# Rescheduling of the PEER fill, gather and sum steps, first expert weights rounded on ScalarE, and TensorE warm-up transposes around the layer start

A Trainium2 kernel in raw Bass, reviewed for correctness before it was run.

## The reference

~~~python
import math
import jax, jax.numpy as jnp
from jax import lax
import numpy as np
D_MODEL = 1024
BATCH = 1
SEQ = 256
DEPTH = 2
CHUNK = 64
Q_BLOCK = 128
HEAD_DIM = 64
EPS = 1e-6
ROPE_THETA = 500000.0
ROPE_DIMS = HEAD_DIM // 4
A_HEADS = 4
A_VDIM = 2 * HEAD_DIM
B_HEADS = 8
B_LEFT_CHUNKS = 8
B_BAND = (B_LEFT_CHUNKS + 1) * CHUNK
REL_CLIP = 128
C_HEADS = 8
BRANCH_WIDTH = 512
N_BRANCH = 3
PEER_HEADS = 8
N_KEYS = 128
N_EXPERTS = N_KEYS * N_KEYS
PEER_QDIM = 256
PEER_HALF = PEER_QDIM // 2
PEER_TOPK = 16
PEER_TOKEN_BLOCK = 128
A_QK_W = A_HEADS * 2 * HEAD_DIM
A_V_W = A_HEADS * A_VDIM
B_W = B_HEADS * HEAD_DIM
C_W = C_HEADS * HEAD_DIM
GATE_W = N_BRANCH * D_MODEL
SPLIT_SIZES = (A_QK_W, A_QK_W, A_V_W, B_W, B_W, B_W, C_W, C_W, C_W, GATE_W)
SPLIT_POINTS = tuple(int(v) for v in np.cumsum(SPLIT_SIZES)[:-1])
IN_COLS = sum(SPLIT_SIZES)
kernel_name = 'hybrid_diff_band_stickbreak_peer'
def rms_norm(x, g):
    xf = x.astype(jnp.float32)
    y = xf * lax.rsqrt(jnp.mean(xf * xf, axis=-1, keepdims=True) + EPS)
    return (y * g.astype(jnp.float32)).astype(x.dtype)
def rope_tables(seq):
    inv = 1.0 / (ROPE_THETA ** (jnp.arange(0, ROPE_DIMS, 2, dtype=jnp.float32) / ROPE_DIMS))
    ang = jnp.arange(seq, dtype=jnp.float32)[:, None] * inv[None, :]
    return jnp.cos(ang), jnp.sin(ang)
def apply_partial_rope(x, cos, sin):
    half = ROPE_DIMS // 2
    x1, x2, xp = x[..., :half], x[..., half:ROPE_DIMS], x[..., ROPE_DIMS:]
    c = cos.astype(x.dtype)
    s = sin.astype(x.dtype)
    return jnp.concatenate([x1 * c - x2 * s, x2 * c + x1 * s, xp], axis=-1)
def diff_attention(q, k, v, lam, subln_g, lam_init):
    B, H, _, S, d = q.shape
    nb = S // Q_BLOCK
    qb = jnp.moveaxis(q.reshape(B, H, 2, nb, Q_BLOCK, d), 3, 0)
    key_chunk = jnp.arange(S) // CHUNK
    scale = d ** -0.5
    def one_block(args):
        qblk, i = args
        s = jnp.einsum('bhcqd,bhckd->bhcqk', qblk, k).astype(jnp.float32) * scale
        q_chunk = (i * Q_BLOCK + jnp.arange(Q_BLOCK)) // CHUNK
        mask = key_chunk[None, :] <= q_chunk[:, None]
        s = jnp.where(mask, s, -jnp.inf)
        p = jax.nn.softmax(s, axis=-1)
        w = p[:, :, 0] - lam * p[:, :, 1]
        return jnp.einsum('bhqk,bhkv->bhqv', w.astype(v.dtype), v)
    o = lax.map(one_block, (qb, jnp.arange(nb)))
    o = jnp.moveaxis(o, 0, 2).reshape(B, H, S, v.shape[-1])
    return rms_norm(o, subln_g) * (1.0 - lam_init)
def chunk_band_attention(q, k, v, rel_bias):
    B, H, S, d = q.shape
    nc = S // CHUNK
    qc = q.reshape(B, H, nc, CHUNK, d)
    def band(t):
        tc = t.reshape(B, H, nc, CHUNK, d)
        tp = jnp.pad(tc, ((0, 0), (0, 0), (B_LEFT_CHUNKS, 0), (0, 0), (0, 0)))
        return jnp.concatenate([tp[:, :, j:j + nc] for j in range(B_LEFT_CHUNKS + 1)], axis=3)
    kb, vb = band(k), band(v)
    s = jnp.einsum('bhcqd,bhckd->bhcqk', qc, kb).astype(jnp.float32) * (d ** -0.5)
    qi = jnp.arange(CHUNK)[:, None]
    m = jnp.arange(B_BAND)[None, :]
    dist = qi + B_LEFT_CHUNKS * CHUNK - m
    rel_idx = jnp.clip(dist, -REL_CLIP, REL_CLIP) + REL_CLIP
    bias = rel_bias[:, rel_idx].astype(jnp.float32)
    valid = (jnp.arange(nc)[:, None] + (jnp.arange(B_BAND) // CHUNK)[None, :] - B_LEFT_CHUNKS) >= 0
    s = jnp.where(valid[None, None, :, None, :], s + bias[None, :, None], -jnp.inf)
    p = jax.nn.softmax(s, axis=-1)
    o = jnp.einsum('bhcqk,bhckd->bhcqd', p.astype(vb.dtype), vb)
    return o.reshape(B, H, S, d)
def stick_breaking_attention(q, k, v):
    B, H, S, d = q.shape
    nb = S // Q_BLOCK
    qb = jnp.moveaxis(q.reshape(B, H, nb, Q_BLOCK, d), 2, 0)
    key_pos = jnp.arange(S)
    scale = d ** -0.5
    def one_block(args):
        qblk, i = args
        z = jnp.einsum('bhqd,bhkd->bhqk', qblk, k).astype(jnp.float32) * scale
        q_pos = i * Q_BLOCK + jnp.arange(Q_BLOCK)
        strict = key_pos[None, :] < q_pos[:, None]
        log_keep = jnp.where(strict, jax.nn.log_sigmoid(-z), 0.0)
        later = lax.cumsum(log_keep, axis=3, reverse=True) - log_keep
        a = jnp.where(strict, jnp.exp(jax.nn.log_sigmoid(z) + later), 0.0)
        return jnp.einsum('bhqk,bhkd->bhqd', a.astype(v.dtype), v)
    o = lax.map(one_block, (qb, jnp.arange(nb)))
    return jnp.moveaxis(o, 0, 2).reshape(B, H, S, d)
def peer(xn, wq, subkeys, u, v):
    B, S, D = xn.shape
    T = B * S
    xt = xn.reshape(T, D)
    q = (xt @ wq).reshape(T, PEER_HEADS, 2, PEER_HALF)
    s = jnp.einsum('thpc,phnc->thpn', q, subkeys).astype(jnp.float32)
    top_s, top_i = lax.top_k(s, PEER_TOPK)
    cand_s = top_s[:, :, 0, :, None] + top_s[:, :, 1, None, :]
    cand_i = top_i[:, :, 0, :, None] * N_KEYS + top_i[:, :, 1, None, :]
    best_s, best_pos = lax.top_k(cand_s.reshape(T, PEER_HEADS, PEER_TOPK * PEER_TOPK), PEER_TOPK)
    expert = jnp.take_along_axis(cand_i.reshape(T, PEER_HEADS, PEER_TOPK * PEER_TOPK), best_pos, axis=-1)
    g = jax.nn.softmax(best_s, axis=-1)
    nb = T // PEER_TOKEN_BLOCK
    def one_block(args):
        xb, eb, gb = args
        ub = u[eb]
        hid = jax.nn.gelu(jnp.einsum('td,thkd->thk', xb, ub), approximate=False)
        vb = v[eb]
        return jnp.einsum('thk,thkd->td', (gb * hid).astype(vb.dtype), vb)
    out = lax.map(one_block, (xt.reshape(nb, PEER_TOKEN_BLOCK, D),
                              expert.reshape(nb, PEER_TOKEN_BLOCK, PEER_HEADS, PEER_TOPK),
                              g.reshape(nb, PEER_TOKEN_BLOCK, PEER_HEADS, PEER_TOPK)))
    return out.reshape(B, S, D)
def setup_inputs(seed: int = 0) -> dict:
    key = jax.random.key(seed)
    ks = jax.random.split(key, 20)
    nrm = lambda k, shape, sc: jax.random.normal(k, shape, jnp.float32) * sc
    gain = lambda k, shape: 1.0 + 0.02 * jax.random.normal(k, shape, jnp.float32)
    return {
        'x': nrm(ks[0], (BATCH, SEQ, D_MODEL), 1.0),
        'norm1_g': gain(ks[1], (DEPTH, D_MODEL)),
        'w_in': nrm(ks[2], (DEPTH, D_MODEL, IN_COLS), D_MODEL ** -0.5),
        'a_qnorm_g': gain(ks[3], (DEPTH, HEAD_DIM)),
        'a_knorm_g': gain(ks[4], (DEPTH, HEAD_DIM)),
        'lam_q1': nrm(ks[5], (DEPTH, HEAD_DIM), 0.1),
        'lam_k1': nrm(ks[6], (DEPTH, HEAD_DIM), 0.1),
        'lam_q2': nrm(ks[7], (DEPTH, HEAD_DIM), 0.1),
        'lam_k2': nrm(ks[8], (DEPTH, HEAD_DIM), 0.1),
        'a_subln_g': gain(ks[9], (DEPTH, A_VDIM)),
        'b_qnorm_g': gain(ks[10], (DEPTH, HEAD_DIM)),
        'b_knorm_g': gain(ks[11], (DEPTH, HEAD_DIM)),
        'b_rel_bias': nrm(ks[12], (DEPTH, B_HEADS, 2 * REL_CLIP + 1), 0.1),
        'w_branch': nrm(ks[13], (DEPTH, N_BRANCH, BRANCH_WIDTH, D_MODEL), BRANCH_WIDTH ** -0.5),
        'w_out': nrm(ks[14], (DEPTH, D_MODEL, D_MODEL), D_MODEL ** -0.5),
        'norm2_g': gain(ks[15], (DEPTH, D_MODEL)),
        'peer_wq': nrm(ks[16], (DEPTH, D_MODEL, PEER_HEADS * PEER_QDIM), D_MODEL ** -0.5),
        'peer_subkeys': nrm(ks[17], (DEPTH, 2, PEER_HEADS, N_KEYS, PEER_HALF), PEER_HALF ** -0.5),
        'peer_u': nrm(ks[18], (DEPTH, N_EXPERTS, D_MODEL), D_MODEL ** -0.5),
        'peer_v': nrm(ks[19], (DEPTH, N_EXPERTS, D_MODEL), PEER_HEADS ** -0.5),
    }
def reference(x, norm1_g, w_in, a_qnorm_g, a_knorm_g, lam_q1, lam_k1, lam_q2, lam_k2,
              a_subln_g, b_qnorm_g, b_knorm_g, b_rel_bias, w_branch, w_out, norm2_g,
              peer_wq, peer_subkeys, peer_u, peer_v):
    B, S, D = x.shape
    cos, sin = rope_tables(S)
    for layer in range(DEPTH):
        lam_init = 0.8 - 0.6 * math.exp(-0.3 * layer)
        h = rms_norm(x, norm1_g[layer])
        proj = h @ w_in[layer]
        (aq, ak, av, bq, bk, bv, cq, ck, cv, gl) = jnp.split(proj, SPLIT_POINTS, axis=-1)
        aq = jnp.transpose(aq.reshape(B, S, A_HEADS, 2, HEAD_DIM), (0, 2, 3, 1, 4))
        ak = jnp.transpose(ak.reshape(B, S, A_HEADS, 2, HEAD_DIM), (0, 2, 3, 1, 4))
        av = jnp.transpose(av.reshape(B, S, A_HEADS, A_VDIM), (0, 2, 1, 3))
        aq = apply_partial_rope(rms_norm(aq, a_qnorm_g[layer]), cos, sin)
        ak = apply_partial_rope(rms_norm(ak, a_knorm_g[layer]), cos, sin)
        lam = (jnp.exp(jnp.sum(lam_q1[layer].astype(jnp.float32) * lam_k1[layer].astype(jnp.float32)))
               - jnp.exp(jnp.sum(lam_q2[layer].astype(jnp.float32) * lam_k2[layer].astype(jnp.float32)))
               + lam_init)
        ya = diff_attention(aq, ak, av, lam, a_subln_g[layer], lam_init)
        ya = jnp.transpose(ya, (0, 2, 1, 3)).reshape(B, S, A_V_W)
        to_heads = lambda t, nh: jnp.transpose(t.reshape(B, S, nh, HEAD_DIM), (0, 2, 1, 3))
        bq = rms_norm(to_heads(bq, B_HEADS), b_qnorm_g[layer])
        bk = rms_norm(to_heads(bk, B_HEADS), b_knorm_g[layer])
        yb = chunk_band_attention(bq, bk, to_heads(bv, B_HEADS), b_rel_bias[layer])
        yb = jnp.transpose(yb, (0, 2, 1, 3)).reshape(B, S, B_W)
        yc = stick_breaking_attention(to_heads(cq, C_HEADS), to_heads(ck, C_HEADS), to_heads(cv, C_HEADS))
        yc = jnp.transpose(yc, (0, 2, 1, 3)).reshape(B, S, C_W)
        branches = jnp.stack([ya, yb, yc], axis=2)
        up = jnp.einsum('bsnw,nwd->bsnd', branches, w_branch[layer])
        gates = jax.nn.sigmoid(gl.reshape(B, S, N_BRANCH, D).astype(jnp.float32)).astype(up.dtype)
        merged = jnp.sum(gates * up, axis=2)
        x = x + merged @ w_out[layer]
        h2 = rms_norm(x, norm2_g[layer])
        x = x + peer(h2, peer_wq[layer], peer_subkeys[layer], peer_u[layer], peer_v[layer])
    return x
_drawn_inputs = setup_inputs
def setup_inputs(seed=0):
    import zlib
    import numpy as np
    out = dict(_drawn_inputs(seed))
    spreads = {}
    factors = {'b_qnorm_g': 4.161, 'b_knorm_g': 4.197}
    for name, (base, spread) in spreads.items():
        noise = np.random.default_rng([zlib.crc32(name.encode()), seed]).standard_normal(out[name].shape)
        drawn = base * np.exp(spread * noise) if base else spread * noise
        out[name] = __import__('jax').numpy.asarray(drawn.astype(out[name].dtype))
    for name, factor in factors.items():
        out[name] = (out[name] * factor).astype(out[name].dtype)
    return out
~~~

## The kernel before

This version passed the check below.

Parts that the change does not touch are left out, as marked.

~~~python
import math
from contextlib import ExitStack
import numpy as np
import concourse.bass as bass
from concourse import mybir
D, T, LAYERS = 1024, 256, 2
P = 128
TT = T // P
KC = D // P
HD = 64
A_HEADS, B_HEADS, C_HEADS = 4, 8, 8
PEER_HEADS, KEYS, TOPK = 8, 128, 16
REL = 128
SLOTS, SLOT = 4, 1024
N_QKV, N_GATE, N_BR, N_OUT, N_WQ = 36, 24, 12, 8, 16
N_STREAM = N_QKV + N_GATE + N_BR + N_OUT + N_WQ
PAIRS = KEYS // 2
EARLY = 24
FILL = PAIRS - EARLY
N_EARLY = 2 * EARLY
N_LAYER = N_STREAM + 4 * PAIRS
N_U = N_EARLY + 2 * FILL
N_POOL = N_U + SLOTS
N_DVE = N_LAYER - N_POOL
SPARSE = 32
DENSE = T - SPARSE
PARTS = P // SPARSE
GROUPS = DENSE // 4
RING = 4 * SPARSE // 32 - 1
GATHERS = 2 * SPARSE
FILL_DOTS = (8, 12, 16, 19, 23, 27, 31, 35, 37, 38)
STEPS = list(FILL_DOTS)
STEPS += [FILL + 2 + i for i in range(SPARSE - len(STEPS))]
FIRST_SUM = STEPS[-1] + 3 - FILL
STEPS += [FILL + FIRST_SUM + i for i in range(SPARSE)]
LAST_SUM = STEPS[-1] - FILL
DOUBLED = [(u * (GROUPS - FILL + 1)) // (FILL - 4) for u in range(FILL)]
def groups_of(pair):
    extra = min(DOUBLED[pair], GROUPS - FILL + 1)
    two = pair and extra > min(DOUBLED[pair - 1], GROUPS - FILL + 1)
    last = pair + extra
    return [(e, n) for e, n in (((0, last - 1), (1, last)) if two else ((1, last),)) if n < GROUPS]
PAIR_OF = {n: pair for pair in range(FILL) for _, n in groups_of(pair)}
BUILT = [4 * sum(1 for n in PAIR_OF if PAIR_OF[n] <= pair) for pair in range(FILL)]
ROUNDS = N_LAYER // SLOTS
N_USED = 27 + 18 + 6 + 6
UP_ORDER = (2, 0, 1)
BLOCKS = (6, 7, 0, 1, 3, 4, 8, 2, 5)
STEP_SLOTS = (2, 1) * 8
STEP_FROM = [sum(STEP_SLOTS[:i]) for i in range(17)]
EPS = 1e-6
SCALE = HD ** -0.5
NEG = -1e30
C_N1, C_N2, C_SUB, C_LAMI, C_OML, C_COS, C_SIN = 0, 8, 16, 17, 18, 19, 35
C_GAIN, C_LAM = 51, 307
C_HEAD = 563
N_PAR = 567
TOK, VV, QKT, GATE, YT, MRG, BIAS, SCR = 0, 6144, 9216, 15360, 21504, 24576, 26624, 28672
ROPE, LAMW, PAR, MASKS = MRG, MRG + 256, SCR + 3072, SCR + 3072 + 608
SRING, PTR, YSQ, YAN, UPT = 0, 1536, 2560, 3584, 4608
PQT, SSB, CAND, EQ, TOPV, TOPI, TOPF, BV, BEST_D = (
# ... lines 62 to 67 left out
class Count:
    def __init__(self):
        self.n = 0
    def one(self, ins):
        self.n += 1
def pool_v(pair, e):
    return N_U + 2 * pair + e
def dve_v(pair, e):
    return N_STREAM + 2 * (pair - 2) + e
def build(nc, x_in, stream, w_u, w_v, subk, params, bias_in, u_rows, gain_rows, out):
    F = mybir.dt.float32
    FR = mybir.dt.float32r
    U32 = mybir.dt.uint32
    BF = mybir.dt.bfloat16
    ALU = mybir.AluOpType
    ACT = mybir.ActivationFunctionType
    AX = mybir.AxisListType
    ctx = ExitStack()
    with ctx:
        def sb(name, shape, dt=F):
            return ctx.enter_context(nc.sbuf_tensor(name, shape, dt))
        def sem(name):
            return ctx.enter_context(nc.semaphore(name))
        def overlay(*tensors):
            with ExitStack() as region:
                return [region.enter_context(nc.sbuf_tensor(n, shape, dt)) for n, shape, dt in tensors]
# ... lines 94 to 125 left out
        ps = ctx.enter_context(nc.psum_tensor("ps", [P, 8, 512], F))
# ... lines 127 to 172 left out
        G = view(0, KEYS, DENSE)
# ... lines 174 to 205 left out
        constants = sem("constants")
        x_ready = [Signal(sem(f"x_ready{n}"), 16) for n in range(4)]
        v_part = Signal(sem("v_part"), 3)
        v_lows = Signal(sem("v_lows"), 4)
        outT_ready = Signal(sem("outT_ready"), 4)
        outT_mm = Signal(sem("outT_mm"), 4)
        xs_loaded = Signal(sem("xs_loaded"), 16 * PARTS)
        gain_loaded = Signal(sem("gain_loaded"), 16)
        rows_known = Signal(sem("rows_known"), 1)
        gathered = [Signal(sem(f"gathered{b}"), 16 * len(range(b, GATHERS, RING))) for b in range(RING)]
        g_taken = Signal(sem("g_taken"), GATHERS)
        hid_gelu = Signal(sem("hid_gelu"), 1)
        wgt_hi = Signal(sem("wgt_hi"), PAIRS - 2)
        sums_moved = Signal(sem("sums_moved"), PARTS - 1)
        diag_ready = Signal(sem("diag_ready"), 1)
        spread_mm = Signal(sem("spread_mm"), 1)
        spread_ready = Signal(sem("spread_ready"), 1)
        renormed = Signal(sem("renormed"), 4)
        squared = Signal(sem("squared"), 4)
        rstd_ready = Signal(sem("rstd_ready"), 4)
        normT_mm = Signal(sem("normT_mm"), 8)
        gained = Signal(sem("gained"), 8)
        hT_hi_ready = Signal(sem("hT_hi_ready"), 12)
        hT_ready = Signal(sem("hT_ready"), 12)
        qkv_mm = Signal(sem("qkv_mm"), 18)
# ... lines 231 to 333 left out
        def _(sp):
# ... lines 335 to 377 left out
            for n in range(4):
                sp.wait_ge(x_ready[n].sem, x_ready[n].at(LAYERS, 16))
                sp.dma_start(out[:, n % 2, (n // 2) * 512:(n // 2 + 1) * 512], x_tile(n)).then_inc(stored, 16)
            sp.wait_ge(stored, 64)
        @block.gpsimd
        def _(pool):
# ... lines 384 to 400 left out
            with pool.Fori(0, LAYERS) as layer:
                for n in range(4):
                    pool.wait_ge(x_ready[n].sem, x_ready[n].at(layer, 16))
                pool.sem_inc(seen_pool, 1)
                def inverse_root(dst, src, count, wait_for, n, ready):
                    pool.wait_ge(wait_for.sem, wait_for.at(layer, n))
                    pool.sem_inc(seen_pool, 1)
                    own.one(nc.gpsimd.tensor_scalar(dst, src, 1.0 / count, EPS, ALU.mult, ALU.add).then_inc(pool_chain, 1))
                    pool.wait_ge(pool_chain, own.n)
                    nc.gpsimd.tensor_tensor(dst, dst, half_neg[:, 0:dst.shape[-1]], ALU.pow
# ... lines 411 to 436 left out
                def gather(q):
                    table, s = (u_rows, q) if q < SPARSE else (w_v.rearrange("l p k n -> (l p k) n"), q - SPARSE)
                    if q >= RING:
                        pool.wait_ge(g_taken.sem, g_taken.at(layer, q - RING + 1))
                        pool.sem_inc(seen_pool, 1)
                    nc.gpsimd.indirect_dma_start(
                        out=ring[q % RING], out_offset=None, in_=table,
                        in_offset=bass.IndirectOffsetOnAxis(ap=row_of[:, s:s + 1], axis=0)
                        ).then_inc(gathered[q % RING].sem, 16)
                with pool.Fori(0, N_EARLY // SLOTS) as r:
                    for i in range(SLOTS):
                        pool.wait_ge(hi_ready.sem, hi_ready.at(layer, r * SLOTS + (N_STREAM + i + 1)))
                        pool.sem_inc(seen_pool, 1)
                        nc.gpsimd.tensor_tensor(w_lo[:, i, :], raw[:, i, :], w_hi[:, i, :].bitcast(F), ALU.subtract
                                                ).then_inc(early_ready.sem, 1)
                asked = RING
                for pair in range(FILL):
                    for e in range(2):
                        n = N_EARLY + 2 * pair + e
                        split_e(n, n % SLOTS)
                    if pair == 4:
                        pool.wait_ge(rows_known.sem, rows_known.at(layer, 1))
                        pool.sem_inc(seen_pool, 1)
                        for q in range(RING):
                            gather(q)
                    while pair > 4 and asked < GATHERS and STEPS[asked - RING] + 2 <= pair:
                        gather(asked)
                        asked += 1
                for pair in range(PAIRS):
                    if pair < 2:
                        for e in range(2):
                            split_e(N_U + 2 * pair + e, 2 * pair + e)
                    while pair and asked < GATHERS and STEPS[asked - RING] + 2 <= FILL + pair:
                        gather(asked)
                        asked += 1
                pool.wait_ge(pool_chain, own.n)
                pool.sem_clear(pool_chain)
                own.n = 0
        @block.tensor
        def _(pe):
# ... lines 477 to 479 left out
            def product(out_, left, right, start, stop, group=False):
                mm(out_, left[0], right[0], start=start, stop=False, skip_group_check=group)
                mm(out_, left[0], right[1], start=False, stop=False, skip_group_check=group)
                return mm(out_, left[1], right[0], start=False, stop=stop, skip_group_check=group)
            def wide_product(bank, weights, kcs):
                for kc in kcs:
                    left = [w[:, kc * P:(kc + 1) * P] for w in weights]
# ... lines 487 to 490 left out
                return last
            pe.wait_ge(constants, 1)
            def transposes(dst, src, count):
                for q in range(count):
                    last = nc.tensor.transpose(dst[:, q * P:(q + 1) * P], src[:, q * P:(q + 1) * P], ident[:])
                return last
            def norm_transposes(done, tiles):
                for n in tiles:
                    done(n)
                    transposes(ps[:, n, :], x_tile(n), 4).then_inc(normT_mm.sem, 1)
            def x_there(n, layer=0):
                pe.wait_ge(x_ready[n].sem, x_ready[n].at(layer, 16))
            norm_transposes(x_there, (0, 1))
            for layer in range(LAYERS):
                def spread():
                    pe.wait_ge(masks_ready.sem, masks_ready.at(layer, 1))
                    pe.wait_ge(diag_ready.sem, diag_ready.at(layer, 1))
                    mm(ps[:, 0, 0:T], ones, diag[:].rearrange("p t q -> p (t q)"), start=True, stop=True
                       ).then_inc(spread_mm.sem, 1)
                def by_token(lhs, bank, n0, signal, first_wait, lhs_wait=lambda k, t: None, after=lambda k: None):
                    for k in range(4):
                        pe.wait_ge(w_ready.sem, w_ready.at(layer, n0 + k + 1))
                        for t in range(TT):
                            lhs_wait(k, t)
                            if k == 0:
                                first_wait(t)
                            for kc in range(2):
                                last = product(ps[:, bank(t), :],
                                               [a[:, 2 * k + kc, t * P:(t + 1) * P] for a in lhs],
                                               [w[:, (n0 + k) % SLOTS, kc * 512:(kc + 1) * 512] for w in (w_hi, w_lo)],
                                               start=(k == 0 and kc == 0), stop=(k == 3 and kc == 1))
                            if k == 3:
                                last.then_inc(signal.sem, 1)
                        if k < 3:
                            last.then_inc(w_used.sem, 1)
                        after(k)
                if layer == 0:
                    norm_transposes(lambda n: x_there(n, layer), (2,))
                def h_wait(k, t):
                    if k % 2 == 0:
                        pe.wait_ge(hT_ready.sem, hT_ready.at(layer, k + t + 1))
                def side_tile(n, ten, t):
                    bank = 4 + (n % 4 if n < 10 else n % 2)
                    if n >= 10:
                        pe.wait_ge(side_ev.sem, side_ev.at(layer, max(10, n - 1)))
                    transposes(ps[:, bank, :], tok[:, ten, t, :], 4).then_inc(side_mm.sem, 1)
                def c_transposes(ten):
                    for t in range(TT):
                        pe.wait_ge(qkv_ev.sem, qkv_ev.at(layer, 2 * (ten - 4) + t + 1))
                        side_tile(2 * (ten - 4) + t, ten, t)
                def ab_transposes(ten):
# ... lines 542 to 799 left out
                gate_group(0, 0)
                pe.wait_ge(early_gelu.sem, early_gelu.at(layer, EARLY))
                pe.sem_inc(seen_pe, 1)
                for u in range(1, FILL):
                    fill_pair(u, u % 2, [(e, n, n % 2) for e, n in groups_of(u)])
                def expert_chunk(k, e, c, first=False):
# ... lines 806 to 808 left out
                    return mm(ps[:, c, 0:DENSE], w_lo[:, 2 * k + e, dims], wgt[:, k, e, 0, :],
                              start=False, stop=False, skip_group_check=True)
                pe.wait_ge(kept_done.sem, kept_done.at(layer, GROUPS))
                pe.wait_ge(wgt_ready.sem, wgt_ready.at(layer, 1))
                for e in range(2):
                    pe.wait_ge(early_ready.sem, early_ready.at(layer, pool_v(0, e) + 1))
                    for c in (0, 1, 4, 5, 6, 7):
                        expert_chunk(0, e, c, first=(e == 0))
                pe.wait_ge(fill_used.sem, fill_used.at(layer, FILL))
                pe.sem_inc(seen_pe, 1)
                for e in range(2):
                    for c in (2, 3):
                        last = expert_chunk(0, e, c, first=(e == 0))
                last.then_inc(v_mm.sem, 1)
                def expert_out(p, k, signal, n):
                    pe.wait_ge(wgt_ready.sem, wgt_ready.at(layer, p + 1))
                    for e in range(2):
                        pe.wait_ge(signal.sem, signal.at(layer, n + (e + 1)))
                        for c in range(KC):
                            last = expert_chunk(k, e, c)
                    last.then_inc(v_mm.sem, 1)
                expert_out(1, 1, early_ready, pool_v(1, 0))
                with pe.Fori(1, PAIRS // 2 - 1) as it:
                    expert_out(it * 2, 0, w_ready, it * 4 + dve_v(0, 0))
                    expert_out(it * 2 + 1, 1, w_ready, it * 4 + dve_v(1, 0))
                expert_out(PAIRS - 2, 0, w_ready, dve_v(PAIRS - 2, 0))
                pe.wait_ge(wgt_ready.sem, wgt_ready.at(layer, PAIRS))
                pe.wait_ge(w_ready.sem, w_ready.at(layer, N_DVE))
                def out_transposes(n):
# ... lines 838 to 841 left out
                for n in range(4):
                    for c in (2 * n, 2 * n + 1):
                        for e in range(2):
                            last = expert_chunk(1, e, c)
                    last.then_inc((v_part if n < 3 else v_mm).sem, 1)
                    if n == 2:
                        out_transposes(0)
# ... lines 849 to 855 left out
        def _(act):
# ... lines 857 to 862 left out
            for layer in range(LAYERS):
# ... lines 864 to 868 left out
                def load_bias():
                    act.dma_start(bias[:].rearrange("p a b -> p (a b)"),
                                  bias_in[bass.ds(layer, 1), :, :].rearrange("a p n -> p (a n)")
                                  ).then_inc(bias_loaded.sem, 16)
                def split(n, layer=layer):
                    if n < SLOTS:
                        act.wait_ge(v_mm.sem, v_mm.at(layer, n // 2 - 1))
                    else:
                        sig, count = used(n - SLOTS)
                        act.wait_ge(sig.sem, sig.at(layer, count))
                    w = w_loaded[n % SLOTS]
                    act.wait_ge(w.sem, w.at(layer, 16 * (n // SLOTS + 1)))
                    f(w_hi[:, n % SLOTS, :], raw[:, n % SLOTS, :], ACT.Copy).then_inc(hi_ready.sem, 1)
                def square_sums(done):
                    for t in range(TT):
                        done(t)
# ... lines 885 to 887 left out
                    f(h_tile(hT_hi, n), htmp[:, n, :].rearrange("p (a b) -> p a b", a=4), ACT.Copy
                      ).then_inc(hT_hi_ready.sem, 1)
                def round_tiles(which, tiles):
                    for n in tiles:
                        act.wait_ge(gained.sem, gained.at(layer, 4 * which + n + 1))
                        round_h(n)
                def take_spread():
                    act.wait_ge(spread_mm.sem, spread_mm.at(layer, 1))
                    f(rstd_b[:], ps[:, 0, 0:T], ACT.Copy).then_inc(spread_ready.sem, 1)
                if layer == 0:
                    split(0)
                round_tiles(0, (0, 1))
                split(1)
                load_small()
                split(2)
                round_tiles(0, (2, 3))
                split(3)
                def rows_ready(t):
                    for n in (t, t + 2):
                        act.wait_ge(x_ready[n].sem, x_ready[n].at(layer, 16))
                square_sums(rows_ready)
                act.wait_ge(lam_sum.sem, lam_sum.at(layer, 1))
                f(lam[:, 2:4], lam[:, 0:2], ACT.Exp).then_inc(lam_exp.sem, 1)
                normed = {0: 0, 1: 1, 3: 2, 4: 3}
                where = {0: tok[:, 0], 1: tok[:, 1], 2: vals[:, 0], 3: tok[:, 2], 4: tok[:, 3],
                         5: vals[:, 1], 6: tok[:, 4], 7: tok[:, 5], 8: vals[:, 2]}
                def take_block(cb):
                    block = BLOCKS[cb]
                    for t in range(TT):
                        bank = 2 * (cb % 2) + t
                        act.wait_ge(qkv_mm.sem, qkv_mm.at(layer, 2 * cb + t + 1))
                        if cb == 0:
                            act.wait_ge(rstd_ready.sem, rstd_ready.at(layer, t + 1))
                        if block in normed:
                            f(sq[:, 2 * normed[block] + t, :], ps[:, bank, :], ACT.Square, scale=rstd[:, t:t + 1]
                              ).then_inc(sq_ready.sem, 1)
                        f(where[block][:, t, :], ps[:, bank, :], ACT.Copy, scale=rstd[:, t:t + 1]).then_inc(qkv_ev.sem, 1)
                def take_side_tile(n, ten, t):
                    act.wait_ge(side_mm.sem, side_mm.at(layer, n + 1))
                    bank = 4 + (n % 4 if n < 10 else n % 2)
                    gain = par[:, C_HEAD + ten:C_HEAD + ten + 1] if ten < 4 else 1.0
                    f(qkT[:, ten, :, t * P:(t + 1) * P], ps[:, bank, :].rearrange("p (a b) -> p a b", a=4),
                      ACT.Copy, scale=gain).then_inc(side_ev.sem, 1)
                def take_c_transposes(ten):
                    for t in range(TT):
# ... lines 933 to 944 left out
                def take_c_scores(c):
                    act.wait_ge(side_mm.sem, side_mm.at(layer, 4 + c + 1))
                    own.one(f(ce[:, c, :], ps[:, 4 + c % 4, :], ACT.Abs, scale=SCALE).then_inc(act_chain, 1))
                    c_abs[c] = own.n
                    f(cz[:, c, :], ps[:, 4 + c % 4, :], ACT.Copy, scale=SCALE).then_inc(side_ev.sem, 1)
                c_exp = {}
                def c_exponents(i):
# ... lines 952 to 959 left out
                def round_keep(i):
# ... lines 961 to 963 left out
                    act.wait_ge(keep_ready.sem, keep_ready.at(layer, i + 1))
                    f(keep_hi[:, 3 * i:3 * i + 3, :], ce[:, 3 * i:3 * i + 3, :], ACT.Copy).then_inc(keep_rounded.sem, 1)
                def c_weights(c):
                    act.wait_ge(loga_ready.sem, loga_ready.at(layer, c + 1))
                    f(cz[:, c, :], cz[:, c, :], ACT.Exp).then_inc(a_exp.sem, 1)
                def take_c_out(o):
                    act.wait_ge(cout_mm.sem, cout_mm.at(layer, o + 1))
                    f(yT[:, 2, 2 * o:2 * o + 2, :], ps[:, 6 + o, :].rearrange("p (a b) -> p a b", a=2),
                      ACT.Copy).then_inc(yc_ready.sem, 1)
                between = {
                    6: ((take_c_transposes, 4),), 9: ((take_c_transposes, 5),),
# ... lines 975 to 991 left out
                def take_gate(cb):
                    if cb is not None:
                        act.wait_ge(gate_mm.sem, gate_mm.at(layer, 2 * cb + 2))
                        f(gate_tile(cb, 1), ps[:, 7, :], ACT.Copy, scale=rstd[:, 1:2]).then_inc(gate_ev[1].sem, 1)
                def after_gates(i):
                    for n in range(STEP_FROM[i], STEP_FROM[i + 1]):
# ... lines 998 to 1045 left out
                act.dma_start(ring[0], gain_rows[bass.ds(layer, 1), :, :].rearrange("a p n -> p (a n)")
                              ).then_inc(gain_loaded.sem, 16)
                def split_e(slot, rnd, sig, count):
                    act.wait_ge(sig.sem, sig.at(layer, count))
                    act.wait_ge(w_loaded[slot].sem, w_loaded[slot].at(layer, rnd * 16 + 16))
                    f(w_hi[:, slot, :], raw[:, slot, :], ACT.Copy).then_inc(hi_ready.sem, 1)
                for n in range(N_WQ):
                    act.wait_ge(pq_mm.sem, pq_mm.at(layer, n + 1))
                    f(q_rest[:, n % 4, :], ps[:, 4 + n % 4, T:2 * T], ACT.Copy).then_inc(pq_rest.sem, 1)
                    if n + SLOTS < N_WQ:
                        split(N_STREAM - N_WQ + n + SLOTS)
# ... lines 1057 to 1070 left out
                def early_pair(q, k, rnd, first=False, between=()):
# ... lines 1072 to 1078 left out
                    f(G[:, at:at + 2, :] if first else G[:, bass.ds(q * 2 + at, 2), :],
                      ps[:, 2 + k, 0:2 * DENSE].rearrange("p (a b) -> p a b", a=2), ACT.Gelu).then_inc(early_gelu.sem, 1)
                def early_pairs(q0, count):
                    with act.Fori(0, count // 2) as r:
                        for k in range(2):
# ... lines 1084 to 1090 left out
                early_pair(EARLY - 2, 0, N_STREAM // SLOTS + (EARLY - 1) // 2)
                def fill_split(n, sig, count):
                    split_e(n % SLOTS, (N_STREAM + N_EARLY + n) // SLOTS, sig, count)
                for e in range(2):
                    fill_split(e, early_mm, EARLY - 1)
                def take_route(t):
                    act.wait_ge(rtT_mm.sem, rtT_mm.at(layer, t + 1))
                    dense = slice(SPARSE if t == 0 else 0, P)
                    f(route[:, :, t * P + dense.start:(t + 1) * P],
                      route_ps(t)[:, 0:2 * P].rearrange("p (a b) -> p a b", a=2)[:, :, dense], ACT.Copy)
                    f(route_hi[:, t * P:(t + 1) * P], route_ps(t)[:, 2 * P:3 * P], ACT.Copy).then_inc(route_ready.sem, 1)
                for t in range(TT):
                    take_route(t)
                act.wait_ge(early_mm.sem, early_mm.at(layer, EARLY))
                f(G[:, KEYS - 2:KEYS, :], ps[:, 3, 0:2 * DENSE].rearrange("p (a b) -> p a b", a=2), ACT.Gelu
                  ).then_inc(early_gelu.sem, 1)
# ... lines 1107 to 1118 left out
                def copy_low(n):
                    act.wait_ge(g_mm.sem, g_mm.at(layer, n + 1))
                    if n:
                        act.wait_ge(g_ready.sem, g_ready.at(layer, n))
                    f(low[:], g_parts[n % 2][:, :, 1, :], ACT.Copy).then_inc(low_copied.sem, 1)
                def take_hidden(u):
                    act.wait_ge(fill_mm.sem, fill_mm.at(layer, 2 * u + 2))
# ... lines 1126 to 1128 left out
                    if built < DENSE:
                        last = f(G[:, fill_key(u):fill_key(u) + 2, built:DENSE], hidden_[:, :, built:DENSE], ACT.Gelu)
                    last.then_inc(fill_gelu.sem, 1)
                for u in range(FILL):
                    for e in range(2):
                        if e == 1:
                            take_hidden(u)
                        for at, n in groups_of(u):
                            if at == e:
                                copy_low(n)
                                if 2 <= n + 1 < GROUPS:
                                    weigh_hot(n + 1)
                        fill_split(2 * u + e + 4, fill_mm, 2 * u + e + 1)
                def round_weights(it, k, at):
                    act.wait_ge(v_mm.sem, v_mm.at(layer, it * 2 + (k - 1)))
                    act.sem_inc(seen_act, 1)
                    f(wgt[:, k, :, 0, :], G[:, bass.ds(it * 4 + at, 2), :], ACT.Copy).then_inc(wgt_hi.sem, 1)
                    for e in range(2):
                        split_e(2 * k + e, it + (N_STREAM + N_U) // SLOTS, v_mm, it * 2 + (k - 1))
                with act.Fori(1, EARLY // 2) as it:
                    for k in range(2):
                        round_weights(it, k, KEYS - N_EARLY + 2 * k)
                act.wait_ge(g_taken.sem, g_taken.at(layer, SPARSE))
                act.sem_inc(seen_act, 1)
                f(hid, hid, ACT.Gelu, scale=scale_of).then_inc(hid_gelu.sem, 1)
                def gather_sums(j):
                    f(ring[j - 1][0:SPARSE, :], xs[j * SPARSE:(j + 1) * SPARSE, :], ACT.Copy).then_inc(sums_moved.sem, 1)
                with act.Fori(EARLY // 2, LAST_SUM // 2) as it:
                    for k in range(2):
                        round_weights(it, k, 2 * k - 2 * EARLY)
                for p in range(LAST_SUM // 2 * 2, PAIRS):
                    round_weights(p // 2, p % 2, 2 * (p % 2) - 2 * EARLY)
                    if p == LAST_SUM + 1:
                        act.wait_ge(g_taken.sem, g_taken.at(layer, GATHERS))
                        act.sem_inc(seen_act, 1)
                    if 1 <= p - LAST_SUM < PARTS:
                        gather_sums(p - LAST_SUM)
                for n in range(4):
                    done, count = (v_part, n + 1) if n < 3 else (v_mm, PAIRS)
                    act.wait_ge(done.sem, done.at(layer, count))
                    act.sem_inc(seen_act, 1)
                    f(v_low[:, 2 * n:2 * n + 2, :], ps[:, 2 * n:2 * n + 2, DENSE:2 * DENSE], ACT.Copy
                      ).then_inc(v_lows.sem, 1)
                    if n == 1 and layer + 1 < LAYERS:
                        split(0, layer + 1)
                act.wait_ge(act_chain, own.n)
                act.sem_clear(act_chain)
                own.n = 0
        @block.vector
        def _(dve):
# ... lines 1179 to 1185 left out
            for layer in range(LAYERS):
                def split(n, layer=layer):
                    for i in n:
                        dve.wait_ge(hi_ready.sem, hi_ready.at(layer, i + 1))
# ... lines 1190 to 1204 left out
                def make_diag():
                    dve.wait_ge(rstd_ready.sem, rstd_ready.at(layer, 4))
                    v.tensor_scalar(diag[:, 0, :], ident[:], rstd[:, 0:1], None, ALU.mult)
                    v.tensor_scalar(diag[:, 1, :], ident[:], rstd[:, 1:2], None, ALU.mult).then_inc(diag_ready.sem, 1)
                def scale_tiles():
                    dve.wait_ge(spread_ready.sem, spread_ready.at(layer, 1))
                    dve.sem_inc(seen_dve, 1)
                    for n in range(4):
                        t = n % 2
                        tile = htmp[:, n, :].rearrange("p (a b) -> p a b", a=4)
                        v.tensor_tensor(tile, tile, rstd_b[:, t * P:(t + 1) * P].unsqueeze(1).broadcast_to([P, 4, P]),
                                        ALU.mult).then_inc(renormed.sem, 1)
                if layer == 0:
                    gain_tiles(0, (0, 1))
                    split((0,))
                    rest_tiles(0, (0, 1))
                gain_tiles(0, (2,))
                split((1,))
                gain_tiles(0, (3,))
                split((2,))
                rest_tiles(0, (2, 3))
                split((3,))
                dve.wait_ge(par_loaded.sem, par_loaded.at(layer, 16))
                dve.sem_inc(seen_dve, 1)
                own.one(v.tensor_tensor(lam_w[:], par[:, C_LAM:C_LAM + 128].rearrange("p (a b) -> p a b", a=2),
                                        par[:, C_LAM + 128:C_LAM + 256].rearrange("p (a b) -> p a b", a=2),
                                        ALU.mult).then_inc(dve_chain, 1))
                dve.wait_ge(dve_chain, own.n)
                v.tensor_reduce(lam[:, 0:2], lam_w[:], AX.X, ALU.add).then_inc(lam_sum.sem, 1)
                dve.wait_ge(lam_exp.sem, lam_exp.at(layer, 1))
# ... lines 1235 to 1297 left out
                def c_mask(c):
# ... lines 1299 to 1301 left out
                    v.scalar_tensor_tensor(out=blocks, in0=blocks, scalar=1.0,
                                           in1=strict.unsqueeze(1).broadcast_to([P, 512 // n, P]),
                                           op0=ALU.min, op1=ALU.mult).then_inc(a_ready.sem, 1)
                def head_block(i):
                    head_sums(2 * i)
# ... lines 1307 to 1542 left out
                def rows(layer=layer):
                    dve.wait_ge(dve_chain, own.n)
                    own.one(v.scalar_tensor_tensor(out=expert, in0=rt_tok[0:SPARSE, 0, 0, :], scalar=float(KEYS),
                                                   in1=rt_tok[0:SPARSE, 0, 1, :], op0=ALU.mult, op1=ALU.add
                                                   ).then_inc(dve_chain, 1))
                    dve.wait_ge(xs_loaded.sem, xs_loaded.at(layer, 16 * PARTS))
                    dve.wait_ge(gain_loaded.sem, gain_loaded.at(layer, 16))
                    own.one(v.tensor_tensor(xs, xs, ring[0], ALU.mult).then_inc(dve_chain, 1))
# ... lines 1551 to 1599 left out
                def keep(n):
# ... lines 1601 to 1603 left out
                    v.tensor_tensor(kept, kept, g_parts[n % 2][:, :, 0, :].rearrange("p t j -> p j t")[:, top:KEYS, :],
                                    ALU.mult).then_inc(kept_done.sem, 1)
                def weigh_fill(u):
                    built = BUILT[u]
# ... lines 1608 to 1617 left out
                route_rest(0)
                dve.wait_ge(dve_chain, own.n)
                make_hot(0)
                make_rest(0)
                make_hot(1)
                route_rest(1)
                make_rest(1)
                dve.wait_ge(dve_chain, own.n)
                dve.wait_ge(early_gelu.sem, early_gelu.at(layer, EARLY))
                def weigh(p):
                    k = p % 2
                    at = KEYS - N_EARLY + 2 * p if p < EARLY else 2 * (p - EARLY)
                    if p < 2:
                        dve.wait_ge(v_mm.sem, v_mm.at(layer, 0))
                        own.one(v.tensor_copy(wgt[:, k, :, 0, :], G[:, at:at + 2, :]).then_inc(dve_chain, 1))
                        dve.wait_ge(dve_chain, own.n)
                    else:
                        dve.wait_ge(wgt_hi.sem, wgt_hi.at(layer, p - 1))
                    v.tensor_tensor(wgt[:, k, :, 1, :], G[:, at:at + 2, :], wgt[:, k, :, 0, :].bitcast(F), ALU.subtract
                                    ).then_inc(wgt_ready.sem, 1)
                def landed(q):
                    signal = gathered[q % RING]
                    dve.wait_ge(signal.sem, signal.at(layer, 16 * (q // RING + 1)))
                def dot(s):
                    landed(s)
                    rows_ = ring[s % RING]
                    v.scalar_tensor_tensor(out=rows_, in0=rows_, scalar=1.0, in1=xs, op0=ALU.mult, op1=ALU.mult,
                                           accum_out=hid[:, s:s + 1]).then_inc(g_taken.sem, 1)
                def share_out():
                    dve.wait_ge(hid_gelu.sem, hid_gelu.at(layer, 1))
                    own.one(v.tensor_tensor(hid, hid, share, ALU.mult).then_inc(dve_chain, 1))
                    dve.wait_ge(dve_chain, own.n)
                def add_rows(s):
# ... lines 1651 to 1659 left out
                    last.then_inc(g_taken.sem, 1)
                def add_sums(j):
                    part = xs[0:SPARSE, :]
                    if j == 0:
                        dve.wait_ge(g_taken.sem, g_taken.at(layer, GATHERS))
                        dve.sem_inc(seen_dve, 1)
                    else:
# ... lines 1667 to 1670 left out
                for u in range(FILL):
# ... lines 1672 to 1679 left out
                    if u == FILL - 2:
                        dve.wait_ge(kept_done.sem, kept_done.at(layer, GROUPS))
                        dve.sem_inc(seen_dve, 1)
                        for p in range(2):
                            weigh(p)
                    weigh_fill(u)
                    if u in STEPS:
                        dot(STEPS.index(u))
                dve.wait_ge(fill_used.sem, fill_used.at(layer, FILL))
                dve.sem_inc(seen_dve, 1)
                for p in range(2, PAIRS):
                    weigh(p)
                    for e in range(2):
                        split_e(2 * p + e, 2 * (p % 2) + e)
                    if p == FIRST_SUM:
                        share_out()
                    if FILL + p in STEPS:
                        q = STEPS.index(FILL + p)
                        if q < SPARSE:
                            dot(q)
                        else:
                            add_rows(q - SPARSE)
                    if 1 <= p - LAST_SUM <= PARTS:
                        add_sums(p - LAST_SUM - 1)
                dve.wait_ge(v_part.sem, v_part.at(layer, 1))
                dve.sem_inc(seen_dve, 1)
                own.one(v.memset(outT[:, :, 0:SPARSE], 0.0).then_inc(dve_chain, 1))
                dve.wait_ge(dve_chain, own.n)
                def turn(n):
                    dve.wait_ge(v_lows.sem, v_lows.at(layer, n + 1))
                    v.tensor_tensor(outT[:, 2 * n:2 * n + 2, SPARSE:T], ps[:, 2 * n:2 * n + 2, 0:DENSE],
                                    v_low[:, 2 * n:2 * n + 2, :], ALU.add).then_inc(outT_ready.sem, 1)
                def add_experts(half):
                    dve.wait_ge(outT_mm.sem, outT_mm.at(layer, 2 * half + 2))
                    dve.sem_inc(seen_dve, 1)
                    for t in range(TT):
                        tile = x_tile(2 * half + t).rearrange("p (a b) -> p a b", a=4)
                        v.tensor_tensor(tile, tile, ps[:, 4 * half:4 * half + 4, t * P:(t + 1) * P], ALU.add
                                        ).then_inc(x_ready[2 * half + t].sem, 16)
                turn(0)
                turn(1)
# ... lines 1721 to 1731 left out
def kernel(x, norm1_g, w_in, a_qnorm_g, a_knorm_g, lam_q1, lam_k1, lam_q2, lam_k2, a_subln_g, b_qnorm_g,
# ... lines 1733 to 1735 left out
    L = LAYERS
# ... lines 1737 to 1785 left out
    args = [nc.dram_tensor(k, a.shape, mybir.dt.from_np(a.dtype), kind="ExternalInput").ap()
            for k, a in arrays.items()]
    out = nc.dram_tensor("out_0", (P, TT, D), mybir.dt.float32, kind="ExternalOutput").ap()
# ... lines 1789 to 1792 left out
~~~

## The change

The change shortens stalls in the PEER phase and at the start of each layer. Gate groups finish two pairs earlier, so ScalarE can round the first two expert weight tiles, and VectorE then only subtracts. The sparse dots, gathers and partial sums move to steps where VectorE has room. TensorE runs throwaway identity transposes into PSUM bank 7 to keep its clock warm, and layer 1 moves its square sums and second weight split forward.

~~~diff
--- before.py
+++ after.py
@@ -27,18 +27,19 @@
 PARTS = P // SPARSE
 GROUPS = DENSE // 4
 RING = 4 * SPARSE // 32 - 1
 GATHERS = 2 * SPARSE
-FILL_DOTS = (8, 12, 16, 19, 23, 27, 31, 35, 37, 38)
+FILL_DOTS = (10, 19, 28, FILL - 3, FILL - 2, FILL - 1)
 STEPS = list(FILL_DOTS)
 STEPS += [FILL + 2 + i for i in range(SPARSE - len(STEPS))]
-FIRST_SUM = STEPS[-1] + 3 - FILL
+FIRST_SUM = STEPS[-1] + 2 - FILL
 STEPS += [FILL + FIRST_SUM + i for i in range(SPARSE)]
 LAST_SUM = STEPS[-1] - FILL
-DOUBLED = [(u * (GROUPS - FILL + 1)) // (FILL - 4) for u in range(FILL)]
+EXTRA = GROUPS - FILL + 3
+DOUBLED = [(u * EXTRA) // (FILL - 6) for u in range(FILL)]
 def groups_of(pair):
-    extra = min(DOUBLED[pair], GROUPS - FILL + 1)
-    two = pair and extra > min(DOUBLED[pair - 1], GROUPS - FILL + 1)
+    extra = min(DOUBLED[pair], EXTRA)
+    two = pair and extra > min(DOUBLED[pair - 1], EXTRA)
     last = pair + extra
     return [(e, n) for e, n in (((0, last - 1), (1, last)) if two else ((1, last),)) if n < GROUPS]
 PAIR_OF = {n: pair for pair in range(FILL) for _, n in groups_of(pair)}
 BUILT = [4 * sum(1 for n in PAIR_OF if PAIR_OF[n] <= pair) for pair in range(FILL)]
@@ -214,9 +215,9 @@
         rows_known = Signal(sem("rows_known"), 1)
         gathered = [Signal(sem(f"gathered{b}"), 16 * len(range(b, GATHERS, RING))) for b in range(RING)]
         g_taken = Signal(sem("g_taken"), GATHERS)
         hid_gelu = Signal(sem("hid_gelu"), 1)
-        wgt_hi = Signal(sem("wgt_hi"), PAIRS - 2)
+        wgt_hi = Signal(sem("wgt_hi"), PAIRS)
         sums_moved = Signal(sem("sums_moved"), PARTS - 1)
         diag_ready = Signal(sem("diag_ready"), 1)
         spread_mm = Signal(sem("spread_mm"), 1)
         spread_ready = Signal(sem("spread_ready"), 1)
@@ -458,9 +459,9 @@
                         pool.wait_ge(rows_known.sem, rows_known.at(layer, 1))
                         pool.sem_inc(seen_pool, 1)
                         for q in range(RING):
                             gather(q)
-                    while pair > 4 and asked < GATHERS and STEPS[asked - RING] + 2 <= pair:
+                    while 4 < pair < FILL - 3 and asked < GATHERS and STEPS[asked - RING] + 2 <= pair:
                         gather(asked)
                         asked += 1
                 for pair in range(PAIRS):
                     if pair < 2:
@@ -499,9 +500,14 @@
                     done(n)
                     transposes(ps[:, n, :], x_tile(n), 4).then_inc(normT_mm.sem, 1)
             def x_there(n, layer=0):
                 pe.wait_ge(x_ready[n].sem, x_ready[n].at(layer, 16))
+            def keep_busy(count, bank):
+                for _ in range(count):
+                    transposes(ps[:, bank, :], ident[:], 1)
+            keep_busy(10, 7)
             norm_transposes(x_there, (0, 1))
+            keep_busy(4, 7)
             for layer in range(LAYERS):
                 def spread():
                     pe.wait_ge(masks_ready.sem, masks_ready.at(layer, 1))
                     pe.wait_ge(diag_ready.sem, diag_ready.at(layer, 1))
@@ -525,8 +531,9 @@
                             last.then_inc(w_used.sem, 1)
                         after(k)
                 if layer == 0:
                     norm_transposes(lambda n: x_there(n, layer), (2,))
+                keep_busy(18 if layer else 6, 7)
                 def h_wait(k, t):
                     if k % 2 == 0:
                         pe.wait_ge(hT_ready.sem, hT_ready.at(layer, k + t + 1))
                 def side_tile(n, ten, t):
@@ -896,17 +903,20 @@
                     f(rstd_b[:], ps[:, 0, 0:T], ACT.Copy).then_inc(spread_ready.sem, 1)
                 if layer == 0:
                     split(0)
                 round_tiles(0, (0, 1))
+                def rows_ready(t):
+                    for n in (t, t + 2):
+                        act.wait_ge(x_ready[n].sem, x_ready[n].at(layer, 16))
                 split(1)
                 load_small()
+                if layer:
+                    square_sums(rows_ready)
                 split(2)
                 round_tiles(0, (2, 3))
                 split(3)
-                def rows_ready(t):
-                    for n in (t, t + 2):
-                        act.wait_ge(x_ready[n].sem, x_ready[n].at(layer, 16))
-                square_sums(rows_ready)
+                if layer == 0:
+                    square_sums(rows_ready)
                 act.wait_ge(lam_sum.sem, lam_sum.at(layer, 1))
                 f(lam[:, 2:4], lam[:, 0:2], ACT.Exp).then_inc(lam_exp.sem, 1)
                 normed = {0: 0, 1: 1, 3: 2, 4: 3}
                 where = {0: tok[:, 0], 1: tok[:, 1], 2: vals[:, 0], 3: tok[:, 2], 4: tok[:, 3],
@@ -1137,8 +1147,14 @@
                             if at == e:
                                 copy_low(n)
                                 if 2 <= n + 1 < GROUPS:
                                     weigh_hot(n + 1)
+                        if u == FILL - 3 and e == 1:
+                            act.wait_ge(kept_done.sem, kept_done.at(layer, GROUPS))
+                            act.sem_inc(seen_act, 1)
+                            for k in range(2):
+                                at = KEYS - N_EARLY + 2 * k
+                                f(wgt[:, k, :, 0, :], G[:, at:at + 2, :], ACT.Copy).then_inc(wgt_hi.sem, 1)
                         fill_split(2 * u + e + 4, fill_mm, 2 * u + e + 1)
                 def round_weights(it, k, at):
                     act.wait_ge(v_mm.sem, v_mm.at(layer, it * 2 + (k - 1)))
                     act.sem_inc(seen_act, 1)
@@ -1147,23 +1163,25 @@
                         split_e(2 * k + e, it + (N_STREAM + N_U) // SLOTS, v_mm, it * 2 + (k - 1))
                 with act.Fori(1, EARLY // 2) as it:
                     for k in range(2):
                         round_weights(it, k, KEYS - N_EARLY + 2 * k)
+                for p in range(EARLY, FIRST_SUM // 2 * 2):
+                    round_weights(p // 2, p % 2, 2 * (p % 2) - 2 * EARLY)
                 act.wait_ge(g_taken.sem, g_taken.at(layer, SPARSE))
                 act.sem_inc(seen_act, 1)
                 f(hid, hid, ACT.Gelu, scale=scale_of).then_inc(hid_gelu.sem, 1)
                 def gather_sums(j):
                     f(ring[j - 1][0:SPARSE, :], xs[j * SPARSE:(j + 1) * SPARSE, :], ACT.Copy).then_inc(sums_moved.sem, 1)
-                with act.Fori(EARLY // 2, LAST_SUM // 2) as it:
+                with act.Fori(FIRST_SUM // 2, LAST_SUM // 2) as it:
                     for k in range(2):
                         round_weights(it, k, 2 * k - 2 * EARLY)
                 for p in range(LAST_SUM // 2 * 2, PAIRS):
                     round_weights(p // 2, p % 2, 2 * (p % 2) - 2 * EARLY)
                     if p == LAST_SUM + 1:
                         act.wait_ge(g_taken.sem, g_taken.at(layer, GATHERS))
                         act.sem_inc(seen_act, 1)
-                    if 1 <= p - LAST_SUM < PARTS:
-                        gather_sums(p - LAST_SUM)
+                    for j in {LAST_SUM + 1: (1, 2), LAST_SUM + 2: (3,)}.get(p, ()):
+                        gather_sums(j)
                 for n in range(4):
                     done, count = (v_part, n + 1) if n < 3 else (v_mm, PAIRS)
                     act.wait_ge(done.sem, done.at(layer, count))
                     act.sem_inc(seen_act, 1)
@@ -1217,10 +1235,13 @@
                 if layer == 0:
                     gain_tiles(0, (0, 1))
                     split((0,))
                     rest_tiles(0, (0, 1))
+                if layer:
+                    split((1,))
                 gain_tiles(0, (2,))
-                split((1,))
+                if layer == 0:
+                    split((1,))
                 gain_tiles(0, (3,))
                 split((2,))
                 rest_tiles(0, (2, 3))
                 split((3,))
@@ -1626,14 +1647,9 @@
                 dve.wait_ge(early_gelu.sem, early_gelu.at(layer, EARLY))
                 def weigh(p):
                     k = p % 2
                     at = KEYS - N_EARLY + 2 * p if p < EARLY else 2 * (p - EARLY)
-                    if p < 2:
-                        dve.wait_ge(v_mm.sem, v_mm.at(layer, 0))
-                        own.one(v.tensor_copy(wgt[:, k, :, 0, :], G[:, at:at + 2, :]).then_inc(dve_chain, 1))
-                        dve.wait_ge(dve_chain, own.n)
-                    else:
-                        dve.wait_ge(wgt_hi.sem, wgt_hi.at(layer, p - 1))
+                    dve.wait_ge(wgt_hi.sem, wgt_hi.at(layer, p + 1))
                     v.tensor_tensor(wgt[:, k, :, 1, :], G[:, at:at + 2, :], wgt[:, k, :, 0, :].bitcast(F), ALU.subtract
                                     ).then_inc(wgt_ready.sem, 1)
                 def landed(q):
                     signal = gathered[q % RING]
@@ -1698,10 +1714,10 @@
                         if q < SPARSE:
                             dot(q)
                         else:
                             add_rows(q - SPARSE)
-                    if 1 <= p - LAST_SUM <= PARTS:
-                        add_sums(p - LAST_SUM - 1)
+                    for j in {LAST_SUM + 1: (0,), LAST_SUM + 2: (1,), LAST_SUM + 3: (2, 3)}.get(p, ()):
+                        add_sums(j)
                 dve.wait_ge(v_part.sem, v_part.at(layer, 1))
                 dve.sem_inc(seen_dve, 1)
                 own.one(v.memset(outT[:, :, 0:SPARSE], 0.0).then_inc(dve_chain, 1))
                 dve.wait_ge(dve_chain, own.n)
~~~

## The check

The check is the build for the chip, then a run in the instruction-level simulator with its race detector on. The run must end, and the outputs must be finite and agree with the reference within bounds. The ways it can end:

A. it passes
B. a data race: two accesses to the same memory (SBUF, PSUM or DRAM) that nothing orders, a PSUM bank conflict among them
C. a semaphore race: a wait that different increments can meet, or an increment or clear that is not ordered with a wait and can change what the wait sees
D. deadlock or hang: instructions wait on each other for ever, whether the build finds the cycle, the simulator stops, or the run times out
E. NaN or inf turns up in an output or on the way
F. wrong values: finite, but they differ from the reference by more than the check allows
G. a read of memory that was never written or still holds another tile's data, or an access out of bounds
H. the build refuses the kernel: no space, an operand or instruction that the hardware rules do not allow, or a check of the builder such as low-precision accumulation
I. the chip stops the program with an error

## The review, before the run

**Schedule constants.** FILL=40, GROUPS=56, RING=3.
- `EXTRA` is 19 and `DOUBLED[u] = u*19//34` rises by at most one per pair. Pair 34 takes groups 52 and 53, pair 35 takes 54, pair 36 takes 55, and 37 to 39 take none. All 56 groups appear once.
- `BUILT[36]` is 224, so `if built < DENSE` simply drops out from pair 36 on. The old version already did that at 38.
- `STEPS` is 10, 19, 28, 37, 38, 39, then 42..67, then 69..100. FIRST_SUM is 29 and LAST_SUM is 60, so the last sums land at p = 61, 62, 63, inside PAIRS=64.

**`wgt_hi`.** ScalarE increments 2 at u=37, 22 in `Fori(1, 12)`, 4 for p=24..27, 32 in `Fori(14, 30)` and 4 for p=60..63. That is 64, matching `Signal(sem("wgt_hi"), PAIRS)`. `weigh(p)` waits for p+1, in the same order.

**`wgt` reuse.** The removed `v_mm.at(layer, 0)` wait is covered. ScalarE waits on `v_mm` at PAIRS in the previous layer before it writes `wgt`, and VectorE waits on `wgt_hi`. The read of `G[:, at:at + 2, :]` is ordered by `kept_done` at GROUPS. Any overlay of `wgt` is not visible; the old write also followed `kept_done`.

**Deadlock at u=37.** `keep(55)` is issued at VectorE's u=36 and needs ScalarE work only up to u=36. VectorE first needs `wgt_hi` at u=38. No cycle.

**Gathers.** Gathers 3, 4 and 5 go out at Pool pairs 12, 21 and 30. Gathers 6, 7 and 8 go out at pair 1 of the second loop, behind dots at u=37..39. `dot(6)` at p=2 needs only those. ScalarE waits for 32 taken after rounding p=27, and `dot(31)` is at p=27, so it is met. Gather 63 goes out at pair 59.

**Last sums.** ScalarE moves parts 1 and 2 at p=61 and part 3 at p=62; VectorE uses part 1 at 62 and parts 2 and 3 at 63. Two back-to-back `add_sums` need the chain wait inside that helper. Consecutive calls already depended on it.

**Layer 1 reorder.** ScalarE's `split(1)` precedes VectorE's early `split((1,))`. `square_sums` needs only the previous layer's `x_ready`, and `split(2)` follows it. No cycle.

**PSUM bank 7: least trust.** `keep_busy(18 if layer else 6, 7)` has no wait of its own and writes `ps[:, 7, 0:128]`. In layer 0 nothing else is using that bank.

At the start of layer 1 the previous layer may still be reading it. `add_experts(1)` reads `ps[:, 4 * half:4 * half + 4, t * P:(t + 1) * P]`, which is banks 4..7. It reports completion through `x_ready[2]` for t=0 and `x_ready[3]` for t=1. TensorE must know both adds complete before it touches bank 7:
- `x_ready[0]` and `x_ready[1]` come from `add_experts(0)` and say nothing about banks 4..7.
- Visible code transposes tile 2 before the filler only under `if layer == 0`.
- Layer 1's new `split((1,))` ahead of `gain_tiles(0, (2,))` suggests that tile 2 arrives late, probably through the `after(k)` hook behind the first weight chunk.

In that case the filler at t=0 hits the same bytes that VectorE is reading. If TensorE held only `x_ready[2]`, the t=1 read would still share bank 7. The Trainium skill's PSUM page says a TensorE write and a VectorE access in one bank and quadrant collide even at disjoint columns.

The order is safe only if the omitted end-of-layer code waits until both adds, those of tiles 2 and 3, are done. No shown line does. Bank 2 or 3 would have been covered by the first two waits, since `add_experts(0)` frees banks 0..3.

**Numerics.** The filler results are never read, and later transposes overwrite the bank. The ScalarE copy into `wgt` is the same rounding that every later pair uses.

Chances: A 0.40, B 0.48, C 0.02, D 0.04, E 0.01, F 0.02, G 0.01, H 0.01, I 0.01.

Forecast: B

## The result

The version failed with a data race.

~~~text
PsumBankConflict: PSUM bank conflict (core 0): DVE READ(ps) and the earlier PE WRITE(ps) both use PSUM bank 7, partitions 0-31, and nothing orders them: the earlier instruction is PE instruction #6921 and engine DVE is only synchronized with PE instructions through #6903. Two engines may not access one 2048-byte PSUM bank within the same 32-partition quadrant at the same time, reads included and whether or not their bytes overlap (here partitions 0-127 on PE and 0-127 on DVE): the bank is one single-ported RAM per partition and the hardware does not arbitrate. On trn2 the NEFF runs to completion and NRT reports TRAINIUM_NC_ERROR_TYPE_PSUM_COLLISION (NRT_EXEC_COMPLETED_WITH_ERR, code 1004), a colliding read can return corrupted data and a colliding Activation or DVE write is mostly dropped; measured for every pairing of a PE write, an Activation read or write and a DVE read or write in one block, clean across quadrants and across banks. Order the two with a semaphore wait, or put them on different banks. (neuron-cc's scheduler fences such pairs, in a pass concourse does not run; Tile serializes the accesses to each PSUM bank.)
Prior Instruction I-6843 :  PE Matmult out=[dt.float32@ps_set+3584:[[4096, 128], [1, 128]]] in=[dt.float32@ident_set:[[128, 128], [1, 128]], dt.float32@ident_set:[[128, 128], [1, 128]]] start_tensor_calc=True stop_tensor_calc=True is_transpose=True tile_size=(128, 128) tile_position=(0, 0) 
Current Instruction I-17197 : DVE TensorTensor out=[dt.float32@x_set+512:[[2048, 128], [1, 512]]] in=[dt.float32@x_set+512:[[2048, 128], [1, 512]], dt.float32@ps_set+2048:[[4096, 128], [512, 4], [1, 128]]] op=AluOpType.add  update:S[x_ready2]+=16
~~~

## The repair

A later version passed the same check. Against the failing version:

~~~diff
--- before.py
+++ after.py
@@ -526,19 +526,19 @@
                                                [w[:, (n0 + k) % SLOTS, kc * 512:(kc + 1) * 512] for w in (w_hi, w_lo)],
                                                start=(k == 0 and kc == 0), stop=(k == 3 and kc == 1))
                             if k == 3:
                                 last.then_inc(signal.sem, 1)
                         if k < 3:
                             last.then_inc(w_used.sem, 1)
                         after(k)
                 if layer == 0:
                     norm_transposes(lambda n: x_there(n, layer), (2,))
-                keep_busy(18 if layer else 6, 7)
+                keep_busy(18 if layer else 6, 2 if layer else 7)
                 def h_wait(k, t):
                     if k % 2 == 0:
                         pe.wait_ge(hT_ready.sem, hT_ready.at(layer, k + t + 1))
                 def side_tile(n, ten, t):
                     bank = 4 + (n % 4 if n < 10 else n % 2)
                     if n >= 10:
                         pe.wait_ge(side_ev.sem, side_ev.at(layer, max(10, n - 1)))
                     transposes(ps[:, bank, :], tok[:, ten, t, :], 4).then_inc(side_mm.sem, 1)
                 def c_transposes(ten):
~~~

## Why

The fault is the filler line at the head of TensorE's layer loop, `keep_busy(18 if layer else 6, 7)`. Its helper issues `transposes(ps[:, bank, :], ident[:], 1)` with no wait of its own, so the layer-1 call is ordered only by whatever TensorE waited for earlier.

**The two instructions.** The PE write goes to `ps_set+3584`, which is 7 × 512, so bank 7, columns 0 to 127. Both of its inputs are `ident_set` and it has `is_transpose=True`, so it is a filler transpose. The DVE read starts at `ps_set+2048`, which is 4 × 512, and takes four steps of 512 by 128 columns: banks 4 to 7, columns 0 to 127. It updates `x_ready2`. That is `add_experts(1)` at t=0, reading `ps[:, 4 * half:4 * half + 4, t * P:(t + 1) * P]`.

**Which filler.** The fillers before the loop and the six in layer 0 precede all of layer 0's products. VectorE's wait on `outT_mm` before its add already orders those. What remains is the layer-1 filler against the add at the end of layer 0. The numbers agree: 6921 − 6903 is 18, the layer-1 count, if each transpose is one numbered PE instruction and #6903 stands directly before the first filler.

**Order of events.** TensorE enters layer 1. Its tile-2 transpose stands before the filler only under `if layer == 0`, so no shown `x_ready[2]` wait comes first, and the report, which has the filler ahead of the add that raises that signal, rules out a hidden one. It then runs 18 transposes into bank 7.

VectorE reaches `add_experts(1)` afterwards. Its wait on `outT_mm` proves that the expert output was written; it says nothing about later PE writes. In the reverse direction, TensorE holds no signal that the read is done.

The matter goes beyond two engines meeting on one bank. In the reported order the filler comes first and covers the very columns that VectorE then adds. For token tile 0, model columns 896 to 1023, the expert sum has been replaced by the transpose of `ident`.

**The repair.** Its one changed line picks bank `2 if layer else 7`. Bank 2 was last read by `add_experts(0)`, whose second add raises `x_ready[1]`, and TensorE needs tiles 0 and 1 before it can transpose them for layer 1. In layer 1 tile 2's own transpose into bank 2 comes later on the same engine and overwrites the filler. Banks 0 and 1, which hold tiles 0 and 1, are left alone.

Layer 0 cannot use bank 2 and keeps bank 7: there tile 2 has just been transposed into bank 2, and a filler would destroy its first 128 columns.

This is a cure. The filler no longer touches bytes with a pending reader, and the later version passed the whole check. The filler counts stay the same. The step tables, `wgt_hi`, the gathers, the sums and the layer-1 reordering are untouched and have nothing to do with the failure.

**Not settled.** The place where layer 1 waits for `x_ready[0]` and `x_ready[1]`, the place of tile 2's transposes in layer 1, and the exact PE instruction numbered 6903, are inferred. The failing run stopped at the conflict, so no output values were compared. The t=1 read takes bank 7 too and would be equally unordered, but no report for it was produced.

## On a chip

Yes, unless both adds of `add_experts(1)` happen to finish before the first filler, which nothing ensures. The Trainium skill's page "PSUM — Partial Sum Buffer" says that a TensorE write and a VectorE access to one bank and quadrant at the same time end with status 1004, and that colliding reads return wrong data. By the code, even without an overlap in time, fillers that land before the add replace part of the expert output, so the result would be wrong with no error raised.

## The review in hindsight

The forecast and the place were right. The deciding step was to ask which signals TensorE must hold before it touches bank 7, and to note that "`x_ready[0]` and `x_ready[1]` come from `add_experts(0)` and say nothing about banks 4..7." Pairing that with the `if layer == 0` guard on tile 2 gave the two accesses the tool named, a layer-1 filler and the t=0 add. It also noted that bank 2 or 3 would have been covered, and bank 2 is what the repair uses.

There is one real flaw, in the numerics line: "The filler results are never read, and later transposes overwrite the bank." Its own bank-7 section had found that the filler hits the bytes of `add_experts(1)` at t=0. If the fillers land first, those results are read and added into `x`. The review treated the matter as a collision with a read in progress and missed that live data is overwritten. Checking who still had to read bank 7's old contents would have shown it.

## What to carry to other kernels

Throwaway instructions still write somewhere. When filler work is added to an engine, name the last reader of the bank it targets and the wait by which the filler's engine knows that this read is done. Check this again for every loop trip, because a bank that is idle in the first layer may hold the previous layer's results in the next. A consumer's wait on its producer orders the data before the read, but does not keep later writes away from it.
